# A change to a kernel

A Trainium2 kernel in raw Bass. Each change is traced through the code before it is run; then its result is given, and at the end why.

## The inputs

From the reference program:

~~~python
D_MODEL = 2048
BATCH = 1
SEQ = 256
DEPTH = 1
DEC_BATCH = 8
DEC_SEQ = 8
PAST_LEN = 256
PAGE_SIZE = 128
GLA_HEADS = 4
GLA_DK = 128
GLA_DV = 256
GLA_GATE_RANK = 16
GLA_TAU = 16.0
GLA_CHUNK = 64
GLA_WIDTH = GLA_HEADS * GLA_DV
NSA_HEADS = 16
NSA_KV = 4
NSA_GROUP = NSA_HEADS // NSA_KV
NSA_HD = 64
NSA_WIDTH = NSA_HEADS * NSA_HD
CMP_LEN = 32
CMP_STRIDE = 16
CMP_HIDDEN = 2 * NSA_HD
SEL_LEN = 64
SEL_TOPN = 16
WINDOW = 512
Q_BLOCK = 128
ROPE_THETA = 10000.0
MIX_WIDTH = GLA_WIDTH + NSA_WIDTH
D_FF = 5632
LN_EPS = 1e-5
ALPHA = (2.0 * DEPTH) ** 0.25
BETA = (8.0 * DEPTH) ** -0.25
NEG = -1e30
SPLIT_SIZES = (GLA_HEADS * GLA_DK, GLA_HEADS * GLA_DK, GLA_WIDTH, GLA_GATE_RANK, GLA_WIDTH,
               NSA_WIDTH, NSA_KV * NSA_HD, NSA_KV * NSA_HD, NSA_KV * NSA_HD, NSA_KV * NSA_HD,
               NSA_KV * NSA_HD, NSA_KV * NSA_HD, NSA_HEADS * 3)
IN_WIDTH = sum(SPLIT_SIZES)
SPLIT_POINTS = tuple(int(p) for p in np.cumsum(SPLIT_SIZES)[:-1])
~~~

The reference program's inputs, by name, type and shape:

~~~text
x_prompt: float32 [1, 256, 2048]
x_sample: float32 [8, 8, 2048]
cache_cmp_kv: float32 [1, 20, 128, 2, 4, 64]
cache_slc_kv: float32 [1, 20, 128, 2, 4, 64]
cache_win_kv: float32 [1, 8, 256, 2, 4, 64]
state_gla: float32 [1, 8, 4, 128, 256]
page_table: int32 [8, 2]
w_ffn1_in: float32 [1, 2048, 11264]
w_ffn1_out: float32 [1, 5632, 2048]
w_in: float32 [1, 2048, 5696]
w_gla_gate2: float32 [1, 16, 512]
b_gla_gate2: float32 [1, 512]
gla_norm_g: float32 [1, 256]
cmp_pos: float32 [1, 2, 32, 64]
cmp_w1: float32 [1, 2, 2048, 128]
cmp_w2: float32 [1, 2, 128, 64]
w_out: float32 [1, 2048, 2048]
w_ffn2_in: float32 [1, 2048, 11264]
w_ffn2_out: float32 [1, 5632, 2048]
ln_g: float32 [1, 3, 2048]
ln_b: float32 [1, 3, 2048]
~~~

## The kernel

This version passes the check below. Parts that the changes do not touch are left out, as marked.

~~~python
from contextlib import ExitStack
import numpy as np
import concourse.bass as bass
from concourse import mybir
from concourse.alu_op_type import AluOpType as ALU
ACT = mybir.ActivationFunctionType
F32 = mybir.dt.float32
F32R = mybir.dt.float32r
U8 = mybir.dt.uint8
I32 = mybir.dt.int32
AX = mybir.AxisListType
P = 128
D = 2048
KD = D // P
TP, NB, TS = 256, 8, 8
T = TP + NB * TS
PAST, PAGE = 256, 128
# ... lines 18 to 22 left out
GH, DV = 4, 256
NH, KV, G, HD = 16, 4, 4, 64
CL, CS = 32, 16
NC = (TP - CL) // CS + 1
# ... lines 27 to 34 left out
LEVELS = 8
GW = PAST + 16
# ... lines 37 to 39 left out
K_ID, K_MEAN, K_RMS, K_ROT, K_COS, K_SIN = 0, 128, 256, 384, 512, 832
K_RESET, K_CAUSAL, K_CMP, K_NEW, K_SEQ = 1152, 1472, 1984, 2016, 2064
# ... lines 42 to 78 left out
    for lv in range(LEVELS):
# ... lines 80 to 95 left out
        L = Layer()
        L.nc, L.A, L.O, L.ctx = nc, A, O, ctx
        L.scope = ctx
        def sem(name):
            return ctx.enter_context(nc.semaphore(name))
        def sb(name, shape, dt=F32, scope=None):
            return (scope or ctx).enter_context(nc.sbuf_tensor(name, shape, dt))
        L.sem, L.sb = sem, sb
        L.bank = [ctx.enter_context(nc.psum_tensor(f"bank{i}", [P, 512], F32)) for i in range(8)]
        L.cst = sb("cst", [P, K_ALL])
        L.lvl = sb("lvl", [P, LEVELS, T], U8)
        L.ln_gb = sb("ln_gb", [P, 2, 3, KD])
        L.xT = sb("xT", [P, KD, T])
        L.raw = [sb(f"raw{a}", [P, KD * P]) for a in range(2)]
        L.proj = sb("proj", [P, NT, T])
        L.gate = sb("gate", [P, T])
        L.hid = [sb(f"cmp_hid{n}", [P, NB + 1, KV, NC]) for n in range(2)]
        L.cmp_bias = sb("cmp_bias", [P, 2])
        L.table = sb("table", [1, NB * NPG], I32)
        L.loaded = [sem(f"loaded{a}") for a in range(2)]
        L.mixw_loaded = [sem(f"mixw_loaded{a}") for a in range(2)]
        L.hi = [sem(f"hi{a}") for a in range(2)]
        L.split = [sem(f"split{a}") for a in range(2)]
        L.multiplied = [sem(f"multiplied{a}") for a in range(2)]
        L.taken = [sem(f"taken{a}") for a in range(2)]
        L.added = [sem(f"added{a}") for a in range(2)]
        L.hidden_made = sem("hidden_made")
        L.cst_loaded = sem("cst_loaded")
        L.stored = sem("stored")
        L.sum_added = sem("sum_added")
        L.total = L.proj[:, 12]
        L.ln = {x: sem("ln_" + x) for x in ("mean", "centred", "squared", "summed", "root", "scaled",
                                            "shifted", "hi", "lo", "kept")}
        L.sums = 0
        L.n_stored = 0
        L.q = 0
        L.q_own = 0
        L.y = 0
        L.h = 0
# ... lines 135 to 142 left out
                L.v_gla = sb("v_gla", [P, 3, GH * DV], scope=s)
# ... lines 144 to 159 left out
    L.operands = ExitStack()
    L.xh = L.sb("xh_" + when, [P, KD, T], F32R, L.operands)
    L.xl = L.sb("xl_" + when, [P, KD, T], F32R, L.operands)
    L.wh = [L.sb(f"wh{a}_{when}", [P, KD * P], F32R, L.operands) for a in range(2)]
    L.wl = [L.sb(f"wl{a}_{when}", [P, KD * P], F32R, L.operands) for a in range(2)]
class LoadInputs:
    def __init__(self, L):
        self.L = L
# ... lines 168 to 173 left out
        self.turned, self.hi_made, self.bank_free, self.vectors_turned = (
            L.sem("x_" + x) for x in ("turned", "hi_made", "bank_free", "vectors_turned"))
    def sync(self, sp):
        L, A = self.L, self.L.A
# ... lines 178 to 185 left out
        L = self.L
        ident = L.cst[:, K_ID:K_ID + P]
# ... lines 188 to 200 left out
        L = self.L
# ... lines 202 to 213 left out
        L = self.L
# ... lines 215 to 227 left out
def multiply_unit(L, pe, q, a, nk, moving, first_wait=None):
# ... lines 229 to 257 left out
        self.L = L
# ... lines 259 to 261 left out
        self.rows = [flat[:, 11264 + 512 * i:11776 + 512 * i].rearrange("p (k a d) -> p k a d", k=KV, a=2)
                     for i in range(4)]
# ... lines 264 to 267 left out
        self.turned, self.taken, self.hidden, self.acted, self.pos_turned, self.pos_taken = (
            L.sem("blocks_" + x) for x in ("turned", "taken", "hidden", "acted", "pos_turned", "pos_taken"))
        self.biased, self.bias_taken = L.sem("blocks_biased"), L.sem("blocks_bias_taken")
    def load_w1(self, sp, n):
        L = self.L
# ... lines 273 to 276 left out
        L = self.L
# ... lines 278 to 299 left out
        L = self.L
        ident = L.cst[:, K_ID:K_ID + P]
# ... lines 302 to 330 left out
        L = self.L
# ... lines 332 to 348 left out
def ffn(L, name, w_in, w_out, before, side=None):
# ... lines 350 to 354 left out
    scope = ExitStack()
# ... lines 356 to 382 left out
            def _(dve):
                before.vector(dve, lambda a: split_unit(L, dve, q0, a, L.loaded, 16, own0, KD))
                for c in range(CH):
                    with dve.Fori(0 if c else 1, FC) as f:
                        split_pair(L, dve, f + (c * per + q0), L.loaded, 16, f + (c * per + own0), KD)
                    with dve.Fori(0, KD // 2) as n:
                        split_pair(L, dve, n + (c * per + (FC + q0)), L.loaded, 16,
                                   n + (c * per + (FC + own0)), FC)
# ... lines 391 to 492 left out
class LayerNorm:
    def __init__(self, L, n):
        self.L, self.n, self.last = L, n, n == 2
        self.t0 = n * KD
        self.sq, self.z, self.work = L.proj[:, 0:4], L.proj[:, 4:8], L.proj[:, 8:11]
# ... lines 498 to 505 left out
        L, ln, t0, ones = self.L, self.L.ln, self.t0, self.L.cst[:, K_MEAN:K_MEAN + P]
# ... lines 507 to 511 left out
    def scalar(self, act):
        L, ln, t0, n, xT, z = self.L, self.L.ln, self.t0, self.n, self.L.xT, self.z
# ... lines 514 to 519 left out
        for k in range(KD):
# ... lines 521 to 525 left out
            act.activation(out, xT[:, k], ACT.Identity, scale=L.ln_gb[:, 0, n, k:k + 1],
                           bias=L.ln_gb[:, 1, n, k:k + 1]).then_inc(ln["shifted"], 1)
# ... lines 528 to 533 left out
        L, ln, t0, n, xT = self.L, self.L.ln, self.t0, self.n, self.L.xT
# ... lines 535 to 563 left out
def projection(L, before):
# ... lines 565 to 576 left out
    scope = ExitStack()
    with scope:
        w_small = L.sb("w_small", [P, KD, 80], scope=scope)
        cleared = L.sem("w_small_cleared")
        with nc.Block() as block:
# ... lines 582 to 604 left out
            def _(dve):
                dve.memset(w_small[:], 0.0).then_inc(cleared, 1)
                before.vector(dve, lambda a: split_unit(L, dve, q0, a, L.loaded, 16, own0, KD))
                with dve.Fori(1, 12) as i:
                    split_pair(L, dve, i + q0, L.loaded, 16, i + own0, KD)
                with dve.Fori(0, 4) as i:
                    split_pair(L, dve, i + (q0 + 12), q_loaded, 32, i, KD)
                with dve.Fori(0, 6) as i:
                    split_pair(L, dve, i + (q0 + 16), L.loaded, 16, i + (own0 + 12), KD)
            @block.tensor
            def _(pe):
# ... lines 616 to 623 left out
                for k in range(KD):
                    mm = pe.matmul(L.bank[2][0:80, 0:T], w_small[:, k], L.xT[:, k],
                                   start=(k == 0), stop=(k == KD - 1))
                mm.then_inc(small_mult, 1)
            @block.scalar
            def _(act):
                before.scalar(act)
                with act.Fori(0, NP) as i:
                    for a in range(2):
                        act.wait_ge(L.multiplied[a], i + (q0 + 2))
                        act.activation(L.proj[:, bass.ds(i * 2 + a, 1), :],
                                       L.bank[a][:, 0:T].rearrange("p (o t) -> p o t", o=1),
                                       ACT.Copy).then_inc(L.taken[a], 1)
# ... lines 637 to 641 left out
            def _(pool):
                before.gpsimd(pool)
    L.q += NP
    L.q_own += NP - 4
def turn_projection(L):
    nc, A, O, bank, proj = L.nc, L.A, L.O, L.bank, L.proj
    roped = [T_NQ + i for i in range(8)] + [T_KV + i for i in (0, 1, 4, 5, 8, 9)]
    NR = len(roped)
    ident = L.cst[:, K_ID:K_ID + P]
    rotated, by_cos, by_sin, rope_done = (L.sem("rope_" + s) for s in ("rotated", "cos", "sin", "done"))
    turned, turned_out = L.sem("turned"), L.sem("turned_out")
    L.kv_stored = L.sem("kv_stored")
    jobs = [("v", t, n) for t in range(3) for n in range(2)] + \
           [("kv", t, n) for t in range(3) for n in range(3)] + [("g", t, 0) for t in range(3)]
    with ExitStack() as scope:
        xc = L.sb("rope_xc", [P, 2, T], scope=scope)
        xs = L.sb("rope_xs", [P, 2, T], scope=scope)
        with nc.Block() as block:
            @block.tensor
            def _(pe):
# ... lines 662 to 666 left out
                for i, (what, t, n) in enumerate(jobs):
# ... lines 668 to 671 left out
                    rows = P if t < 2 else T - TP
                    b = bank[2 + i % 4]
                    if what == "g":
                        mm = pe.transpose(b[0:rows, 0:48], L.gate[0:48, t * P:t * P + rows],
                                          ident[0:48, 0:48])
                    else:
                        base = (T_GV if what == "v" else T_KV) + 4 * n
                        for j in range(4):
                            mm = pe.transpose(b[0:rows, j * P:(j + 1) * P],
                                              proj[:, base + j, t * P:t * P + rows], ident)
                    mm.then_inc(turned, 1)
            @block.scalar
            def _(act):
                for i, (what, t, n) in enumerate(jobs):
                    act.wait_ge(turned, i + 1)
                    rows = P if t < 2 else T - TP
                    b = bank[2 + i % 4]
                    if what == "g":
                        act.activation(L.gate_tok[0:rows, t], b[0:rows, 0:48], ACT.Copy).then_inc(turned_out, 1)
                    else:
                        to = L.v_gla if what == "v" else L.kv_tok
                        act.activation(to[0:rows, t, n * 512:(n + 1) * 512], b[0:rows, :], ACT.Copy
                                       ).then_inc(turned_out, 1)
            @block.gpsimd
            def _(pool):
                for i, t in enumerate(roped):
                    if i >= 2:
                        pool.wait_ge(rope_done, i - 1)
                    pool.tensor_tensor(xc[:, i % 2], proj[:, t], L.cst[:, K_COS:K_COS + T], ALU.mult
                                       ).then_inc(by_cos, 1)
            @block.vector
            def _(dve):
                for i, t in enumerate(roped):
                    dve.wait_ge(rotated, i + 1)
                    dve.tensor_tensor(xs[:, i % 2], bank[i % 2][:, 0:T], L.cst[:, K_SIN:K_SIN + T],
                                      ALU.mult).then_inc(by_sin, 1)
                    dve.wait_ge(by_sin, i + 1)
                    dve.wait_ge(by_cos, i + 1)
                    dve.tensor_tensor(proj[:, t], xc[:, i % 2], xs[:, i % 2], ALU.add
                                      ).then_inc(rope_done, 1)
            @block.sync
            def _(sp):
                sp.dma_start(O["win_s"][0, :, 0:PAST - TS].rearrange("b r s k d -> b r (s k d)"),
                             A["cache_win_kv"][0, :, TS:PAST].rearrange("b r s k d -> b r (s k d)")
                             ).then_inc(L.stored, 16)
                L.n_stored += 1
                for t in range(3):
                    for n, what in enumerate(("cmp", "slc", "win")):
# ... lines 720 to 724 left out
                        elif what != "win":
                            dst = O[what + "_s"][0].rearrange("b t s k d -> (b t) (s k d)")
                            sp.dma_start(dst, L.kv_tok[0:64, 2, n * 512:(n + 1) * 512]
                                         ).then_inc(L.kv_stored, 16)
                        else:
                            for b in range(NB):
                                dst = O["win_s"][0, b, PAST - TS:PAST].rearrange("t s k d -> t (s k d)")
                                sp.dma_start(dst, L.kv_tok[b * TS:(b + 1) * TS, 2, 1024:1536]
                                             ).then_inc(L.kv_stored, 16)
                sp.wait_ge(L.kv_stored, 16 * (6 + 2 + NB))
class Chain:
    def __init__(self, eng, sem):
        self.eng, self.sem, self.n = eng, sem, 0
    def __call__(self, ins):
        self.n += 1
        ins.then_inc(self.sem, 1)
    def settle(self):
        self.eng.wait_ge(self.sem, self.n)
def gla(L, s):
    nc, A, O, bank, proj = L.nc, L.A, L.O, L.bank, L.proj
    TT = GH * T
    NS = NB * TS
    gw2 = L.sb("gw2", [P, GH * P], scope=s)
# ... lines 748 to 757 stand in the diff
    k = proj[:, T_GK:T_GK + GH]
    ident = L.cst[:, K_ID:K_ID + P]
    w_loaded = L.sem("gla_w_loaded")
    logit, biased, dve_s, act_s, pool_s = (L.sem("gla_" + x) for x in
                                           ("logit", "biased", "dve", "act", "pool"))
    with nc.Block() as block:
        @block.sync
        def _(sp):
            sp.dma_start(gw2[64:80], A["w_gla_gate2"][0]).then_inc(w_loaded, 16)
            with nc.allow_non_contiguous_dma(reason="small vectors, feature-major"):
                sp.dma_start(gb2[:], A["b_gla_gate2"][0].rearrange("(h p) -> p h", p=P)).then_inc(w_loaded, 16)
                sp.dma_start(norm_g[:], A["gla_norm_g"][0].rearrange("(h p) -> p h", p=P)).then_inc(w_loaded, 16)
        @block.tensor
        def _(pe):
            pe.wait_ge(w_loaded, 48)
            for h in range(GH):
                pe.matmul(bank[h][:, 0:T], gw2[64:80, h * P:(h + 1) * P], L.gate[64:80, :],
                          start=True, stop=True).then_inc(logit, 1)
        @block.scalar
        def _(act):
            act.wait_ge(w_loaded, 48)
            for h in range(GH):
# ... lines 780 to 790 stand in the diff
            dve.wait_ge(act_s, 1)
# ... lines 792 to 952 stand in the diff
                if b >= 2:
                    sp.wait_ge(st_made, GH * (b - 1))
                sp.dma_start(s0[b % 2], A["state_gla"][0, b].rearrange("h k v -> k h v")
                             ).then_inc(st_in[b % 2], 16)
                if b >= 1:
                    sp.wait_ge(st_made, GH * b)
                    sp.dma_start(O["gla_s"][0, b - 1].rearrange("h k v -> k h v"), s_new[(b - 1) % 2]
                                 ).then_inc(st_out[(b - 1) % 2], 16)
            sp.wait_ge(st_made, GH * NB)
# ... lines 962 to 985 stand in the diff
                          skip_group_check=True)
                pe.matmul(b[:, P:TP], L.v_gla[:, 0, vc], attx[:, h], start=False, stop=False,
                          skip_group_check=True)
                pe.matmul(b[:, P:TP], L.v_gla[:, 1, vc], att[:, h, P:TP], start=False, stop=False,
# ... lines 990 to 1026 stand in the diff
        def _(act):
            act.wait_ge(nd, GH)
            act.activation(t, v, ACT.Sqrt).then_inc(na, 1)
            act.activation(sq[:], proj[:, T_GR:T_GR + 2 * GH], ACT.Silu).then_inc(silu, 1)
        @block.vector
        def _(dve):
            ch = Chain(dve, nd)
            for h in range(GH):
                ch(dve.tensor_scalar(v[:, h], ms_bank[h][:, 0:T], EPS, None, ALU.add))
            dve.wait_ge(na, 1)
            for step in (lambda: dve.reciprocal(r, t),
                         lambda: dve.tensor_tensor(t, v, r, ALU.mult),
                         lambda: dve.tensor_tensor(t, t, r, ALU.mult),
                         lambda: dve.tensor_scalar(t, t, -0.5, 1.5, ALU.mult, ALU.add),
                         lambda: dve.tensor_tensor(r, r, t, ALU.mult)):
# ... lines 1042 to 1044 left out
            for n in range(2 * GH):
                ch(dve.tensor_tensor(og[:, n], og[:, n], r[:, n // 2], ALU.mult))
            ch.settle()
            dve.wait_ge(silu, 1)
            for n in range(2 * GH):
                ch(dve.scalar_tensor_tensor(out=proj[:, T_OG + n], in0=og[:, n], scalar=norm_g[:, n % 2:n % 2 + 1],
                                            in1=sq[:, n], op0=ALU.mult, op1=ALU.mult))
            ch.settle()
def compress(L, s):
    nc, A, O, bank = L.nc, L.A, L.O, L.bank
    NQ = NB + 1
    LT = CL // 2
    ident = L.cst[:, K_ID:K_ID + P]
    hid, bias = L.hid, L.cmp_bias
    rows = L.sb("cmp_rows", [P, 2, KV, 2, HD], scope=s)
# ... lines 1060 to 1064 left out
    turned, taken, cleared, hidden, acted, k_ready, v_ready, done = (
        L.sem("cmp_" + x) for x in ("turned", "taken", "cleared", "hidden", "acted", "k", "v", "done"))
    with nc.Block() as block:
# ... lines 1068 to 1091 left out
        def _(pe):
            pe.wait_ge(rows_in, 64)
            for n in range(2):
                for kv in range(KV):
                    mm = pe.transpose(bank[n][:, kv * P:(kv + 1) * P],
                                      rows[:, n, kv].rearrange("p a d -> p (a d)"), ident)
                mm.then_inc(turned, 1)
            pe.wait_ge(w_in, 64)
            for n in range(2):
                pe.wait_ge(taken, n + 1)
                for l in range(LT):
                    mm = pe.matmul(bank[4 + n][:, 0:KV * NC], w1[n][:, l],
                                   R[:, n, :, l:l + 8 * (NC - 1) + 1:8], start=(l == 0), stop=(l == LT - 1))
                mm.then_inc(hidden, 1)
            pe.wait_ge(acted, 1)
            for a in range(2):
                mm = pe.matmul(bank[0][a * HD:(a + 1) * HD, 0:NQ * 2 * NC], w2[:, 0], hid[0][:, :, a:KV:2, :],
                               start=True, stop=True)
            mm.then_inc(k_ready, 1)
            pe.wait_ge(acted, 2)
            for b in range(NQ):
                if b >= 2:
                    pe.wait_ge(done, b)
                for kv in range(KV):
                    mm = pe.matmul(bank[6 + b % 2][0:NC, kv * HD:(kv + 1) * HD], hid[1][:, b, kv],
                                   w2[:, 1], start=True, stop=True)
                mm.then_inc(v_ready, 1)
        @block.scalar
        def _(act):
            for n in range(2):
                act.wait_ge(turned, n + 1)
                act.activation(R[:, n].rearrange("p k m -> p (k m)"), bank[n][:], ACT.Copy).then_inc(taken, 1)
            for n in range(2):
                act.wait_ge(hidden, n + 1)
                act.activation(hid[n][:, NB].rearrange("p k n -> p (k n)"), bank[4 + n][:, 0:KV * NC],
                               ACT.Gelu_apprx_tanh, bias=bias[:, n:n + 1]).then_inc(acted, 1)
        @block.vector
        def _(dve):
            dve.memset(L.k_cmp[:], 0.0).then_inc(cleared, 1)
            dve.memset(L.v_small[:], 0.0).then_inc(cleared, 1)
            dve.wait_ge(k_ready, 1)
            dve.wait_ge(cleared, 2)
            dve.tensor_copy(L.k_cmp[:, :, :, 0:NC],
                            bank[0][:, 0:NQ * 2 * NC].rearrange("p (b k n) -> p b k n", b=NQ, k=2)
                            ).then_inc(done, 1)
            for b in range(NQ):
                dve.wait_ge(v_ready, b + 1)
                dve.tensor_copy(L.v_small[0:NC, 2, b], bank[6 + b % 2][0:NC, 0:256]).then_inc(done, 1)
def attention(L, s):
    nc, A, O, bank, proj = L.nc, L.A, L.O, L.bank, L.proj
    mix = proj[:, T_NQ:T_NQ + 8]
    ident = L.cst[:, K_ID:K_ID + P]
    S = [L.sb(f"scores{i}", [P, 2, GW], scope=s) for i in range(2)]
# ... lines 1145 to 1165 left out
    scored, masked, maxed, exped, summed, weighed, turned, taken, out_ready, out_taken, filled = (
        L.sem("att_" + x) for x in ("scored", "masked", "maxed", "exped", "summed", "weighed", "turned",
# ... lines 1168 to 1170 left out
    with nc.Block() as block:
# ... lines 1172 to 1187 left out
        def _(pe):
            def scores(i):
# ... lines 1190 to 1206 left out
                for p in range(2):
# ... lines 1208 to 1213 left out
                    mm = pe.matmul(small[o, 32:48], qT, L.k_cmp[:, b, p], start=True, stop=True)
                mm.then_inc(scored, 1)
            def turn(x):
                if turn_no[x]:
                    pe.wait_ge(taken, 2 * turn_no[x])
                if x < 0:
                    b = -1 - x
                    pe.wait_ge(k_in[b % 2], 64 * (b // 2 + 1))
                    for n in range(2):
                        for p in range(2):
                            for g in range(NPG):
                                mm = pe.transpose(bank[4 + n][:, p * PAST + g * P:p * PAST + (g + 1) * P],
# ... lines 1226 to 1413 left out
    scope = ExitStack()
# ... lines 1415 to 1418 left out
            def _(sp):
                with sp.Fori(0, NP) as n:
                    for a in range(2):
                        sp.wait_ge(L.split[a], n + (q0 + 1))
                        cols = bass.ds(n * (2 * P) + a * P, P)
                        raw = L.raw[a][:].rearrange("p (k n) -> p k n", n=P)
                        sp.dma_start(raw[:, 0:8], gla_rows[:, :, cols]).then_inc(L.mixw_loaded[a], 16)
                        for h in range(2):
                            for half in range(2):
                                sp.dma_start(raw[half * HD:(half + 1) * HD, 8 + 4 * h:12 + 4 * h],
                                             nsa_rows[half, :, h, :, cols]).then_inc(L.mixw_loaded[a], 16)
            @block.scalar
            def _(act):
                for k in range(KD):
                    act.activation(L.xh[:, k], mix_tile(L, k), ACT.Copy).then_inc(hi_made, 1)
                with act.Fori(0, NP) as n:
                    take_parts(L, act, part, n + q0, n + y0, 1.0)
            @block.vector
            def _(dve):
                for k in range(KD):
                    dve.wait_ge(hi_made, k + 1)
                    dve.tensor_tensor(L.xl[:, k], mix_tile(L, k), L.xh[:, k].bitcast(F32), ALU.subtract
                                      ).then_inc(lo_made, 1)
                with dve.Fori(0, NP) as n:
                    split_pair(L, dve, n + q0, L.mixw_loaded, 5 * 16, n, KD)
            @block.tensor
            def _(pe):
                for a in range(2):
                    multiply_unit(L, pe, q0, a, KD, (L.xh, L.xl),
                                  (lambda pe, k: pe.wait_ge(lo_made, k + 1)) if a == 0 else None)
                with pe.Fori(1, NP) as n:
                    for a in range(2):
                        multiply_unit(L, pe, n + q0, a, KD, (L.xh, L.xl))
            @block.gpsimd
            def _(pool):
                add_last_parts(L, pool, part, q0, y0, sums0)
# ... lines 1455 to 1460 left out
    nc, O, bank = L.nc, L.O, L.bank
    turned, taken, y_out = L.sem("y_turned"), L.sem("y_taken"), L.sem("y_out")
    ident = L.cst[:, K_ID:K_ID + P]
    rows = [P, P, T - TP]
# ... lines 1465 to 1468 left out
            def _(pe):
                norm.tensor(pe)
                for c in range(4):
                    norm.ready(pe, 4 * c + 3)
                    for t in range(3):
                        i = 3 * c + t
                        if i >= 4:
                            pe.wait_ge(taken, i - 3)
                        for j in range(4):
                            mm = pe.transpose(bank[4 + i % 4][0:rows[t], j * P:(j + 1) * P],
                                              L.xT[:, 4 * c + j, t * P:t * P + rows[t]], ident)
                        mm.then_inc(turned, 1)
            @block.scalar
            def _(act):
                norm.scalar(act)
            @block.vector
            def _(dve):
                norm.vector(dve, None)
                for i in range(12):
                    c, t = i // 3, i % 3
                    dve.wait_ge(turned, i + 1)
                    dve.tensor_copy(y[t][0:rows[t], c * 512:(c + 1) * 512], bank[4 + i % 4][0:rows[t], :]
                                    ).then_inc(taken, 1)
            @block.sync
            def _(sp):
                for half in range(2):
                    cols = slice(half * (D // 2), (half + 1) * (D // 2))
                    for t in range(3):
                        sp.wait_ge(taken, 6 * half + 4 + t)
                        dst = O["y_p"][0, t * P:(t + 1) * P, cols] if t < 2 else \
                            O["y_s"].rearrange("b t d -> (b t) d")[:, cols]
                        sp.dma_start(dst, y[t][0:rows[t], cols]).then_inc(y_out, 16)
                sp.wait_ge(y_out, 6 * 16)
                sp.wait_ge(L.stored, 16 * L.n_stored)
# ... lines 1503 to 1505 left out
_OUTS = [("y_p", (1, TP, D)), ("y_s", (NB, TS, D)),
# ... lines 1507 to 1510 left out
def kernel(**inputs):
# ... lines 1512 to 1516 left out
    A = {n: nc.dram_tensor("in_" + n, a.shape, mybir.dt.from_np(a.dtype), kind="ExternalInput").ap()
         for n, a in arrays.items()}
    O = {n: nc.dram_tensor("out_" + n, shape, F32, kind="ExternalOutput").ap() for n, shape in _OUTS}
# ... lines 1520 to 1522 left out
~~~

## The check

Each version is built for the chip and then run in the instruction-level simulator with its race detector on. The run must end, and the outputs must be finite and agree with the reference within bounds. A version can fail by a data race, a semaphore race, a deadlock, NaN or inf, wrong values, a read of memory that it has not written, or a refusal by the build. The simulator fills memory that was never written with NaN and refuses most reads of bytes that still belong to an earlier tile.

## Change 1, to the kernel above

~~~diff
--- before.py
+++ after.py
@@ -748,10 +748,13 @@
     gb2 = L.sb("gb2", [P, GH], scope=s)
     norm_g = L.sb("norm_g", [P, 2], scope=s)
     B = L.sb("decay", [P, GH, T], scope=s)
-    EE = L.sb("decay_e", [P, 2, GH, T], scope=s)
-    E, E2 = EE[:, 0], EE[:, 1]
-    three = L.sb("gla_three", [P, 3, GH, T], scope=s)
-    QL, KL, att = three[:, 0], three[:, 1], three[:, 2]
+    D_ = [L.sb(f"decay_diff{i}", [P, GH, T], scope=s) for i in range(2)]
+    E_ = [L.sb(f"decay_e{i}", [P, GH, T], scope=s) for i in range(2)]
+    E = D_[0]
+    sq = L.sb("gla_sq", [P, 2 * GH, T], scope=s)
+    QL = [L.sb("q_level", [P, GH, T], scope=s), sq[:, 0:GH]]
+    KL = [L.sb("k_level", [P, GH, T], scope=s), sq[:, GH:2 * GH]]
+    att = L.sb("gla_att", [P, GH, T], scope=s)
     attx = L.sb("gla_attx", [P, GH, P], scope=s)
     k_tok = L.sb("k_tok", [P, 3, GH * P], scope=s)
     q = proj[:, T_GQ:T_GQ + GH]
@@ -780,11 +783,11 @@
                 act.wait_ge(logit, h + 1)
                 act.activation(B[:, h], bank[h][:, 0:T], ACT.Identity, bias=gb2[:, h:h + 1]).then_inc(biased, 1)
             act.wait_ge(biased, GH)
-            act.activation(E, B[:], ACT.Abs).then_inc(act_s, 1)
+            act.activation(E[:], B[:], ACT.Abs).then_inc(act_s, 1)
             act.wait_ge(act_s, 1)
-            act.activation(E, E, ACT.Exp, scale=-1.0).then_inc(act_s, 1)
+            act.activation(E[:], E[:], ACT.Exp, scale=-1.0).then_inc(act_s, 1)
             act.wait_ge(act_s, 2)
-            act.activation(E, E, ACT.Ln, bias=1.0).then_inc(act_s, 1)
+            act.activation(E[:], E[:], ACT.Ln, bias=1.0).then_inc(act_s, 1)
         @block.vector
         def _(dve):
             dve.wait_ge(biased, GH)
@@ -792,161 +795,151 @@
             dve.tensor_scalar(B[:], B[:], 0.0, None, ALU.min).then_inc(dve_s, 1)
             dve.wait_ge(act_s, 3)
             dve.wait_ge(dve_s, 1)
-            dve.tensor_tensor(B[:], B[:], E, ALU.subtract).then_inc(dve_s, 1)
+            dve.tensor_tensor(B[:], B[:], E[:], ALU.subtract).then_inc(dve_s, 1)
             dve.wait_ge(dve_s, 2)
-            dve.tensor_scalar(E, B[:], 1.0 / 16.0, None, ALU.mult).then_inc(dve_s, 1)
+            dve.tensor_scalar(E[:], B[:], 1.0 / 16.0, None, ALU.mult).then_inc(dve_s, 1)
             dve.wait_ge(dve_s, 3)
             for h in range(GH):
                 dve.tensor_tensor_scan(B[:, h], L.cst[:, K_RESET:K_RESET + T], E[:, h], 0.0,
                                        ALU.mult, ALU.add).then_inc(dve_s, 1)
             dve.tensor_scalar(proj[:, T_GQ:T_GQ + GH], proj[:, T_GQ:T_GQ + GH], P ** -0.5, None, ALU.mult
                               ).then_inc(dve_s, 1)
-    diff, made_e, made_q, made_k, scored, merged = (L.sem("gla_lv_" + x) for x in
-                                                    ("diff", "e", "q", "k", "scored", "merged"))
-    made_abs = L.sem("gla_lv_abs")
-    with nc.Block() as block:
-        @block.vector
-        def _(dve):
-            dve.memset(att, 0.0).then_inc(merged, 1)
-            for lv in range(LEVELS + 1):
-                if lv > 0:
-                    S = 1 << lv
-                    if lv >= 2:
-                        dve.wait_ge(made_e, lv - 1)
-                    if lv <= 6:
-                        v = B[:].rearrange("p h (n s) -> p (h n) s", s=S)
-                        e = E.rearrange("p h (n s) -> p (h n) s", s=S)
-                        r = v[:, :, S // 2 - 1:S // 2].to_broadcast([P, GH * T // S, S])
-                        ins = dve.tensor_tensor(e, v, r, ALU.subtract)
-                    else:
-                        for h in range(GH):
-                            v = B[:, h, 0:TP].rearrange("p (n s) -> p n s", s=S)
-                            e = E[:, h, 0:TP].rearrange("p (n s) -> p n s", s=S)
-                            r = v[:, :, S // 2 - 1:S // 2].to_broadcast([P, TP // S, S])
-                            ins = dve.tensor_tensor(e, v, r, ALU.subtract)
-                    ins.then_inc(diff, 1)
-                    dve.wait_ge(made_e, lv)
-                    if lv >= 1:
-                        dve.wait_ge(scored, GH * lv)
-                    dve.tensor_tensor(QL, q, E2, ALU.mult).then_inc(made_q, 1)
-                for h in range(GH):
-                    dve.wait_ge(scored, GH * lv + h + 1)
-                    b = bank[(GH * lv + h) % 8]
-                    dve.wait_ge(merged, 1 + (GH * lv + h))
-                    if lv == LEVELS:
-                        dve.tensor_copy(attx[:, h], b[:, 0:P]).then_inc(merged, 1)
-                    elif lv <= 3:
-                        dve.copy_predicated(att[:, h, 0:TP], L.lvl[:, lv, 0:TP], b[:, 0:TP])
-                        dve.copy_predicated(att[0:NS, h, TP:T], L.lvl[0:NS, lv, TP:T], b[0:NS, TP:T]
-                                            ).then_inc(merged, 1)
-                    else:
-                        dve.copy_predicated(att[:, h, 0:TP], L.lvl[:, lv, 0:TP], b[:, 0:TP]
-                                            ).then_inc(merged, 1)
-        @block.scalar
-        def _(act):
-            for lv in range(1, LEVELS + 1):
-                act.wait_ge(diff, lv)
-                if lv >= 2:
-                    act.wait_ge(made_q, lv - 1)
-                    act.wait_ge(made_k, lv - 1)
-                act.activation(E, E, ACT.Abs).then_inc(made_abs, 1)
-                act.wait_ge(made_abs, lv)
-                act.activation(E2, E, ACT.Exp, scale=-1.0).then_inc(made_e, 1)
-        @block.gpsimd
-        def _(pool):
-            for lv in range(1, LEVELS + 1):
-                pool.wait_ge(made_e, lv)
-                pool.wait_ge(scored, GH * lv)
-                pool.tensor_tensor(KL, k, E2, ALU.mult).then_inc(made_k, 1)
-        @block.tensor
-        def _(pe):
-            for lv in range(LEVELS + 1):
-                ql, kl = (QL, KL) if lv else (q, k)
-                if lv:
-                    pe.wait_ge(made_q, lv)
-                    pe.wait_ge(made_k, lv)
-                for h in range(GH):
-                    n = GH * lv + h
-                    b = bank[n % 8]
-                    if n >= 8:
-                        pe.wait_ge(merged, 1 + n - 7)
-                    if lv == LEVELS:
-                        mm = pe.matmul(b[:, 0:P], kl[:, h, 0:P], ql[:, h, P:TP], start=True, stop=True)
-                    else:
-                        for t in range(3 if lv <= 3 else 2):
-                            rows = P if t < 2 else NS
-                            c = slice(t * P, t * P + rows)
-                            mm = pe.matmul(b[0:rows, c], kl[:, h, c], ql[:, h, c], start=True, stop=True)
-                    mm.then_inc(scored, 1)
-    decayed, eb_made, q_in, k_out, turned, k_tok_made, o_ready, o_taken = (
-        L.sem("gla_o_" + x) for x in ("decayed", "eb", "q_in", "k_out", "turned", "k_tok", "ready", "taken"))
-    v_made, st_mult, st_made, sp_ready, sp_taken, joined, squared, ms_ready = (
-        L.sem("gla_s_" + x) for x in ("v", "mult", "made", "p_ready", "p_taken", "joined", "squared", "ms"))
+    diff, made_abs, made_e, made_q, made_k, scored, merged = (
+        L.sem("gla_lv_" + x) for x in ("diff", "abs", "e", "q", "k", "scored", "merged"))
+    turned, k_tok_made, o_ready, o_taken, eb_made, q_in = (
+        L.sem("gla_o_" + x) for x in ("turned", "k_tok", "ready", "taken", "eb", "q_in"))
+    k_made, st_mult, st_made, sp_ready, sp_taken, joined, squared, ms_ready = (
+        L.sem("gla_s_" + x) for x in ("k", "mult", "made", "p_ready", "p_taken", "joined", "squared", "ms"))
     st_in = [L.sem(f"state_in{i}") for i in range(2)]
     st_out = [L.sem(f"state_out{i}") for i in range(2)]
     s0 = [L.raw[0][:, i * 1024:(i + 1) * 1024].rearrange("p (h v) -> p h v", h=GH) for i in range(2)]
     s_new = [L.raw[1][:, i * 1024:(i + 1) * 1024].rearrange("p (h v) -> p h v", h=GH) for i in range(2)]
-    v_one = [L.sb(f"v_one{i}", [64, GH * DV], scope=s) for i in range(2)]
-    s_prompt = L.sb("s_prompt", [P, GH, DV], scope=s)
-    last_e = L.sb("last_e", [P, GH, NB], scope=s)
+    k_one = [L.sb(f"k_one{i}", [NS, GH * P], scope=s) for i in range(2)]
+    EB = L.sb("decay_samples", [P, GH, NS], scope=s)
+    QS = L.sb("q_samples", [P, GH, NS], scope=s)
     og = proj[:, T_GV:T_GV + 2 * GH]
-    sq = L.sb("gla_sq", [P, 2 * GH, T], scope=s)
     inter = bank[4]
-    ms_bank = [bank[i] for i in (2, 3, 6, 7)]
+    ms_bank = bank[0:4]
+    s_prompt = D_[1][:].rearrange("p h t -> p (h t)")[:, 0:GH * DV].rearrange("p (h v) -> p h v", h=GH)
+    assert NB == LEVELS
     with nc.Block() as block:
         @block.vector
         def _(dve):
-            for h in range(GH):
-                dve.tensor_tensor(E[:, h, 0:TP], B[:, h, TP - 1:TP].to_broadcast([P, TP]),
-                                  B[:, h, 0:TP], ALU.subtract).then_inc(decayed, 1)
-                v = B[:, h, TP:T].rearrange("p (n s) -> p n s", s=TS)
-                dve.tensor_tensor(E[:, h, TP:T].rearrange("p (n s) -> p n s", s=TS),
-                                  v[:, :, TS - 1:TS].to_broadcast([P, NB, TS]), v, ALU.subtract
-                                  ).then_inc(decayed, 1)
-            dve.wait_ge(eb_made, 1)
-            dve.tensor_tensor(KL, k, E2, ALU.mult).then_inc(k_out, 1)
-            dve.wait_ge(eb_made, 2)
-            dve.tensor_tensor(QL[:, :, TP:T], q[:, :, TP:T], E[:, :, TP:T], ALU.mult).then_inc(q_in, 1)
-            dve.tensor_copy(last_e[:], E[:, :, TP + TS - 1:T:TS]).then_inc(q_in, 1)
-            dve.wait_ge(q_in, 2)
-            for b in range(NB):
-                if b >= 2:
-                    dve.wait_ge(st_mult, GH * (b - 1))
-                dve.tensor_scalar(v_one[b % 2][:], L.v_gla[0:64, 2], L.cst[0:64, K_SEQ + b:K_SEQ + b + 1],
-                                  None, ALU.mult).then_inc(v_made, 1)
+            def difference(n):
+                if n >= 2:
+                    dve.wait_ge(made_e, n - 1)
+                D1 = D_[n % 2]
+                if n == 0:
+                    dve.tensor_tensor(D1[:, :, 0:TP], B[:, :, 0:TP],
+                                      B[:, :, TP - 1:TP].to_broadcast([P, GH, TP]), ALU.subtract)
+                    v, d = (x[:, :, TP:T].rearrange("p h (n s) -> p h n s", s=TS) for x in (B, D1))
+                    ins = dve.tensor_tensor(d, v, v[:, :, :, TS - 1:TS].to_broadcast([P, GH, NB, TS]),
+                                            ALU.subtract)
+                elif n <= 6:
+                    S = 1 << n
+                    v, d = (x[:].rearrange("p h (n s) -> p (h n) s", s=S) for x in (B, D1))
+                    ins = dve.tensor_tensor(d, v, v[:, :, S // 2 - 1:S // 2].to_broadcast([P, GH * T // S, S]),
+                                            ALU.subtract)
+                else:
+                    S = 1 << n
+                    for h in range(GH):
+                        v, d = (x[:, h, 0:TP].rearrange("p (n s) -> p n s", s=S) for x in (B, D1))
+                        ins = dve.tensor_tensor(d, v, v[:, :, S // 2 - 1:S // 2].to_broadcast([P, TP // S, S]),
+                                                ALU.subtract)
+                ins.then_inc(diff, 1)
+            def merge(lv):
+                for h in range(GH):
+                    dve.wait_ge(scored, GH * lv + h + 1)
+                    dve.wait_ge(merged, 1 + GH * lv + h)
+                    b = bank[h]
+                    if lv == LEVELS:
+                        ins = dve.tensor_copy(attx[:, h], b[:, 0:P])
+                    else:
+                        ins = dve.copy_predicated(att[:, h, 0:TP], L.lvl[:, lv, 0:TP], b[:, 0:TP])
+                        if lv <= 3:
+                            ins = dve.copy_predicated(att[0:NS, h, TP:T], L.lvl[0:NS, lv, TP:T],
+                                                      b[0:NS, TP:T])
+                    ins.then_inc(merged, 1)
+            def state(b):
                 if b >= 2:
                     dve.wait_ge(st_out[b % 2], 16 * (b // 2))
                 dve.wait_ge(st_in[b % 2], 16 * (b // 2 + 1))
                 for h in range(GH):
                     dve.wait_ge(st_mult, GH * b + h + 1)
+                    at = (h % 2) * DV
                     dve.scalar_tensor_tensor(out=s_new[b % 2][:, h], in0=s0[b % 2][:, h],
-                                             scalar=last_e[:, h, b:b + 1],
-                                             in1=bank[5 + h % 2][:, 0:DV], op0=ALU.mult, op1=ALU.add
+                                             scalar=EB[:, h, (b + 1) * TS - 1:(b + 1) * TS],
+                                             in1=bank[5 + h // 2][:, at:at + DV], op0=ALU.mult, op1=ALU.add
                                              ).then_inc(st_made, 1)
-            dve.wait_ge(o_taken, 2 * GH)
+            difference(0)
+            difference(1)
+            dve.memset(att[:], 0.0).then_inc(merged, 1)
+            dve.wait_ge(eb_made, 1)
+            dve.tensor_tensor(QS[:], q[:, :, TP:T], EB[:], ALU.mult).then_inc(q_in, 1)
+            for lv in range(1, LEVELS + 1):
+                if lv < LEVELS:
+                    difference(lv + 1)
+                dve.wait_ge(made_e, lv + 1)
+                if lv >= 2:
+                    dve.wait_ge(scored, GH * (lv - 1))
+                dve.tensor_tensor(QL[lv % 2][:], q, E_[lv % 2][:], ALU.mult).then_inc(made_q, 1)
+                merge(lv - 1)
+                if lv >= 2:
+                    state(lv - 2)
+            merge(LEVELS)
+            state(NB - 1)
+            dve.wait_ge(st_mult, GH * NB)
             for n in range(2 * GH):
+                dve.wait_ge(o_taken, n + 1)
                 o = og[:, n, TP:T].rearrange("p (b t) -> p b t", t=TS)
                 dve.tensor_tensor(o, o, inter[:].rearrange("p (b n t) -> p n b t", n=2 * GH, t=TS)[:, n],
                                   ALU.add).then_inc(joined, 1)
         @block.scalar
         def _(act):
-            act.wait_ge(decayed, 2 * GH)
-            act.activation(E2, E, ACT.Exp).then_inc(eb_made, 1)
-            act.wait_ge(eb_made, 1)
-            act.activation(E[:, :, TP:T], B[:, :, TP:T], ACT.Exp).then_inc(eb_made, 1)
-            for t in range(3):
-                rows = P if t < 2 else NS
-                act.wait_ge(turned, t + 1)
-                act.activation(k_tok[0:rows, t], bank[t][0:rows, :], ACT.Copy).then_inc(k_tok_made, 1)
+            def one_sequence(b):
+                if b >= 2:
+                    act.wait_ge(st_mult, GH * (b - 1))
+                act.activation(k_one[b % 2][:], k_tok[0:NS, 2], ACT.Copy,
+                               scale=L.cst[0:NS, K_SEQ + b:K_SEQ + b + 1]).then_inc(k_made, 1)
+            act.activation(EB[:], B[:, :, TP:T], ACT.Exp).then_inc(eb_made, 1)
+            for n in range(LEVELS + 1):
+                act.wait_ge(diff, n + 1)
+                if n >= 2:
+                    act.wait_ge(made_k, n - 1)
+                if n >= 3:
+                    act.wait_ge(made_q, n - 2)
+                act.activation(D_[n % 2][:], D_[n % 2][:], ACT.Abs).then_inc(made_abs, 1)
+                act.wait_ge(made_abs, n + 1)
+                act.activation(E_[n % 2][:], D_[n % 2][:], ACT.Exp, scale=-1.0).then_inc(made_e, 1)
+                if n == 1:
+                    for t in range(3):
+                        rows = P if t < 2 else NS
+                        act.wait_ge(turned, t + 1)
+                        act.activation(k_tok[0:rows, t], bank[5 + t][0:rows, :], ACT.Copy
+                                       ).then_inc(k_tok_made, 1)
+                    act.wait_ge(k_tok_made, 3)
+                if n >= 2:
+                    one_sequence(n - 2)
+            one_sequence(NB - 1)
             for n in range(2 * GH):
                 act.wait_ge(o_ready, n + 1)
                 act.activation(og[:, n], bank[n % 4][:, 0:T], ACT.Copy).then_inc(o_taken, 1)
+            for h in range(GH):
+                act.wait_ge(joined, 2 * h + 2)
+                act.activation(sq[:, 2 * h:2 * h + 2], og[:, 2 * h:2 * h + 2], ACT.Square).then_inc(squared, 1)
             for i in range(2):
                 act.wait_ge(sp_ready, i + 1)
-                act.activation(s_prompt[:, 2 * i:2 * i + 2], bank[i][:].rearrange("p (h v) -> p h v", h=2),
+                act.activation(s_prompt[:, 2 * i:2 * i + 2], bank[5 + i][:].rearrange("p (h v) -> p h v", h=2),
                                ACT.Copy).then_inc(sp_taken, 1)
-            act.wait_ge(joined, 2 * GH)
-            act.activation(sq[:], og, ACT.Square).then_inc(squared, 1)
+        @block.gpsimd
+        def _(pool):
+            for n in range(LEVELS + 1):
+                pool.wait_ge(made_e, n + 1)
+                if n == 2:
+                    pool.wait_ge(turned, 3)
+                if n >= 3:
+                    pool.wait_ge(scored, GH * (n - 1))
+                pool.tensor_tensor(KL[n % 2][:], k, E_[n % 2][:], ALU.mult).then_inc(made_k, 1)
         @block.sync
         def _(sp):
             for b in range(NB):
@@ -962,24 +955,65 @@
             sp.dma_start(O["gla_s"][0, NB - 1].rearrange("h k v -> k h v"), s_new[(NB - 1) % 2]
                          ).then_inc(st_out[(NB - 1) % 2], 16)
             sp.wait_ge(sp_taken, 2)
-            sp.dma_start(O["gla_p"][0, 0].rearrange("h k v -> k h v"), s_prompt[:]).then_inc(L.stored, 16)
+            sp.dma_start(O["gla_p"][0, 0].rearrange("h k v -> k h v"), s_prompt).then_inc(L.stored, 16)
             L.n_stored += 1
             for i in range(2):
                 sp.wait_ge(st_out[i], 16 * NB // 2)
             sp.wait_ge(L.stored, 16 * L.n_stored)
         @block.tensor
         def _(pe):
-            pe.wait_ge(k_out, 1)
+            def scores(lv):
+                ql, kl = (QL[lv % 2], KL[lv % 2]) if lv else (q, k)
+                if lv:
+                    pe.wait_ge(made_q, lv)
+                    pe.wait_ge(made_k, lv + 1)
+                for h in range(GH):
+                    b = bank[h]
+                    if lv:
+                        pe.wait_ge(merged, 1 + GH * (lv - 1) + h + 1)
+                    if lv == LEVELS:
+                        mm = pe.matmul(b[:, 0:P], kl[:, h, 0:P], ql[:, h, P:TP], start=True, stop=True)
+                    else:
+                        for t in range(3 if lv <= 3 else 2):
+                            rows = P if t < 2 else NS
+                            c = slice(t * P, t * P + rows)
+                            mm = pe.matmul(b[0:rows, c], kl[:, h, c], ql[:, h, c], start=True, stop=True)
+                    mm.then_inc(scored, 1)
+            def state(b):
+                pe.wait_ge(st_in[b % 2], 16 * (b // 2 + 1))
+                for n in range(2 * GH):
+                    h, c = n // 2, n % 2
+                    at = (b * 2 * GH + n) * TS
+                    pe.matmul(inter[:, at:at + TS], s0[b % 2][:, h, c * P:(c + 1) * P],
+                              QS[:, h, b * TS:(b + 1) * TS], start=True, stop=True)
+                pe.wait_ge(k_made, b + 1)
+                for h in range(GH):
+                    if b:
+                        pe.wait_ge(st_made, (b - 1) * GH + 2 * (h // 2) + 2)
+                    at = (h % 2) * DV
+                    pe.matmul(bank[5 + h // 2][:, at:at + DV], k_one[b % 2][:, h * P:(h + 1) * P],
+                              L.v_gla[0:NS, 2, h * DV:(h + 1) * DV], start=True, stop=True
+                              ).then_inc(st_mult, 1)
+            scores(0)
+            pe.wait_ge(made_k, 1)
             for t in range(3):
                 rows = P if t < 2 else NS
                 for h in range(GH):
-                    mm = pe.transpose(bank[t][0:rows, h * P:(h + 1) * P], KL[:, h, t * P:t * P + rows], ident)
+                    mm = pe.transpose(bank[5 + t][0:rows, h * P:(h + 1) * P],
+                                      KL[0][:, h, t * P:t * P + rows], ident)
                 mm.then_inc(turned, 1)
-            pe.wait_ge(k_tok_made, 3)
+            pe.wait_ge(q_in, 1)
+            for lv in range(1, LEVELS + 1):
+                scores(lv)
+                if lv == 1:
+                    pe.wait_ge(k_tok_made, 3)
+                state(lv - 1)
             for n in range(2 * GH):
                 h, c = n // 2, n % 2
                 b = bank[n % 4]
                 vc = slice(h * DV + c * P, h * DV + (c + 1) * P)
+                if n == 0:
+                    pe.wait_ge(merged, 1 + GH * (LEVELS + 1))
                 if n >= 4:
                     pe.wait_ge(o_taken, n - 3)
                 pe.matmul(b[:, 0:P], L.v_gla[:, 0, vc], att[:, h, 0:P], start=True, stop=False,
@@ -990,37 +1024,22 @@
                           skip_group_check=True)
                 pe.matmul(b[:, TP:T], L.v_gla[0:NS, 2, vc], att[0:NS, h, TP:T], start=False, stop=True,
                           skip_group_check=True).then_inc(o_ready, 1)
-            pe.wait_ge(q_in, 2)
-            for b in range(NB):
-                pe.wait_ge(st_in[b % 2], 16 * (b // 2 + 1))
-                for n in range(2 * GH):
-                    h, c = n // 2, n % 2
-                    at = (b * 2 * GH + n) * TS
-                    pe.matmul(inter[:, at:at + TS], s0[b % 2][:, h, c * P:(c + 1) * P],
-                              QL[:, h, TP + b * TS:TP + (b + 1) * TS], start=True, stop=True)
-                pe.wait_ge(v_made, b + 1)
-                for h in range(GH):
-                    if b * GH + h >= 2:
-                        pe.wait_ge(st_made, b * GH + h - 1)
-                    pe.matmul(bank[5 + h % 2][:, 0:DV], k_tok[0:NS, 2, h * P:(h + 1) * P],
-                              v_one[b % 2][:, h * DV:(h + 1) * DV], start=True, stop=True
-                              ).then_inc(st_mult, 1)
-            pe.wait_ge(o_taken, 2 * GH)
+            pe.wait_ge(st_made, GH * NB)
             for h in range(GH):
                 for t in range(2):
-                    mm = pe.matmul(bank[h // 2][:, (h % 2) * DV:(h % 2 + 1) * DV],
+                    mm = pe.matmul(bank[5 + h // 2][:, (h % 2) * DV:(h % 2 + 1) * DV],
                                    k_tok[:, t, h * P:(h + 1) * P], L.v_gla[:, t, h * DV:(h + 1) * DV],
                                    start=(t == 0), stop=(t == 1))
                 if h % 2:
                     mm.then_inc(sp_ready, 1)
-            pe.wait_ge(squared, 1)
-            pe.wait_ge(st_made, GH * NB)
+            pe.wait_ge(o_taken, 2 * GH)
             for h in range(GH):
+                pe.wait_ge(squared, h + 1)
                 for c in range(2):
                     mm = pe.matmul(ms_bank[h][:, 0:T], L.cst[:, K_RMS:K_RMS + P], sq[:, 2 * h + c],
                                    start=(c == 0), stop=(c == 1))
             mm.then_inc(ms_ready, 1)
-    v, r, t = QL, KL, att
+    v, r, t = QL[0][:], KL[0][:], att[:]
     nd, na, silu = L.sem("gla_n_dve"), L.sem("gla_n_root"), L.sem("gla_n_silu")
     with nc.Block() as block:
         @block.scalar
~~~

### Trace

1. Hunks in order.
 - Buffers: `EE` and `three` give way to `D_[2]`, `E_[2]`, `QL[2]`, `KL[2]` and `att`. `QL[1]` and `KL[1]` are the halves of `sq`, and `E = D_[0]`.
 - Gate block: `E` becomes `E[:]`.
 - The level block and the output/state block become one. Scores use banks 0-3, `inter` is bank 4, transposes use banks 5-7 and states use banks 5-6. `v_one` gives way to `k_one`, `last_e` to `EB`, and `QS` is new. `s_prompt` lies on `D_[1]`.
 - Semaphores: `k_made` replaces `v_made`; `decayed` and `k_out` go.
 - Tail: prompt states go to banks 5-6, squares go per head, and `ms_bank` is banks 0-3.

2. Space. With T = 320, one [P, 4, T] buffer is 5120 B. Before: 10240 + 15360 + 8192 + 4096 + 128 + 10240 = 48256 B. After: 10240 + 10240 + 10240 + 5120 + 5120 + 5120 + 4096 + 1024 + 1024 = 52224 B. Growth is 3968 B per partition. The total needs declarations that are left out, so it cannot be formed.

3. Differences. `difference(0)` forms B minus its last value in `D_[0]`, over 0:256 and then by samples of 8. Is the sign right? Later `ACT.Abs` and `ACT.Exp` with `scale=-1.0` give exp(-|d|). B is a running sum of non-positive logs, so this equals the former exp(last - B). The sample operand has free dims 4, 8, 8. The Trainium skill gives `tensor_tensor` three 3-D patterns and counts the channels separately, so it fits. At n = 7 and 8 only 0:TP is rewritten; TP:T holds finite values from n = 5 and 6, so `Abs` reads nothing unwritten.

4. Reuse of `D_` and `E_`. `difference(2)` waits `made_e` 1, meaning the Exp of n = 0 has read `D_[0]`; `difference(8)` waits 7, the Exp of n = 6. Act at n = 2 waits `made_k` 1, the only reader of E for n = 0. At n = 5 it waits `made_k` 4 and `made_q` 3, which are the readers of n = 3. At n = 8 it waits 7 and 6, the readers of n = 6. These close.

5. Reuse of `QL` and `KL`. Pool n = 2 overwrites `KL[0]` after `turned` 3, so the transposes have read it. At n = 3 it waits `scored` 8, the scores of levels 0 and 1; at n = 8 it waits 28, levels 0 to 6. DVE level 5 waits `scored` 16, levels 0 to 3, and overwrites `QL[1]` of level 3. PE waits `made_q` lv and `made_k` lv + 1, where the extra one counts n = 0. Closed.

6. Score banks. PE `scores(1)`, h = 0, waits `merged` 2: the memset and the merge of level 0, head 0. `scores(8)`, h = 3, waits 1 + 28 + 4 = 33, the merge of level 7, head 3. DVE head h waits `scored` 4·lv + h + 1. PE then writes a different bank from the one DVE reads. `merged` ends at 1 + 36 = 37, which the output loop waits for. No collision in banks 0-3.

7. Deadlock. DVE at lv = 1 merges level 0, which needs nothing made. PE `state(0)` needs `k_tok_made` 3 (Act n = 1, after `turned`) and `k_made` 1 (Act n = 2, needing `diff` 3, issued at DVE lv = 1, and `made_k` 1). DVE lv = 2 then reaches `state(0)`. Middle: `one_sequence(2)` waits `st_mult` 4, from PE `state(0)`. PE `state(1)` waits `st_made` 2 and 4, from DVE `state(0)` at lv = 2. Last: `one_sequence(7)` waits `st_mult` 24, from `state(5)`; `state(7)` follows. Sync loads b = 2 after `st_made` 4 and stores b = 1 after 8. No cycle.

8. State bank, the new placement. PE runs, for each h, `pe.matmul(bank[5 + h // 2][:, at:at + DV], ...).then_inc(st_mult, 1)` with `at = (h % 2) * DV`. Heads 0 and 1 therefore share bank 5 (columns 0:256 and 256:512), heads 2 and 3 bank 6. The removed code used `bank[5 + h % 2][:, 0:DV]`, so successive heads were in different banks.

9. Across sequences: PE for b = 1, h = 0 and 1, waits `st_made` 2, so both DVE reads of bank 5 for b = 0 are done; h = 2 and 3 wait 4. That direction closes.

10. Within one sequence, may DVE read head 0 while PE writes head 1? DVE `state(b)` waits `st_mult` 4b + 1, which the head 0 matmul alone meets, and then reads `bank[5][:, 0:256]`. The head 1 matmul is next in the PE queue; its wait is `st_made` (b-1)·4 + 2, already met by the previous sequence, and for b = 0 there is none. So it starts writing bank 5, columns 256:512, on the same 128 partitions while DVE may be reading.

11. Does another wait order them? At lv = 2 DVE passes `merge(1)`, which waits `scored` 8, from `scores(1)`; PE issues that before `state(0)`. `st_in` and `st_out` come from DMAs. At the end `merge(8)` waits for `scores(8)`, again before `state(7)`. Nothing DVE waits on lies after the head 1 matmul, and PE does not wait for the head 0 read. The same holds for heads 2 and 3 in bank 6, in all eight sequences.

12. The columns are disjoint, so no byte is shared. The Trainium skill's PSUM page says two engines on one bank and quadrant at once collide even at disjoint columns, and the hardware does not stall. That makes this a PSUM bank conflict. Whether the two overlap in time depends on how late DVE arrives: if merging holds it back past the head 1 matmul, they miss each other on that run, but no line guarantees it.

13. State values. `k_one` is `k_tok[0:NS, 2]` scaled by the sequence mask column; masking k rather than v gives the same product. `EB` at column (b + 1)·8 - 1 is the former `last_e`. `k_one[b % 2]` is rewritten after `st_mult` 4(b - 1), past its reader. `QS` is written before `q_in` 1.

14. Tail. Act writes `sq` squares after `joined`, behind `o_ready`, which follows `scores(7)` on PE, so the `QL[1]` and `KL[1]` reads are over. `s_prompt` overwrites `D_[1]` after the Exp of n = 7, ordered through DVE's `made_e` wait and PE. DVE's join follows `o_taken` n + 1 and `st_mult` 32, past every `inter` write. Prompt matmuls wait `st_made` 32 and signal only after both heads of a bank. `ms_bank` writes follow `o_taken` 8. These close.

15. Weighing. Buffers, counts and values hold. The one open access is step 10: DVE reading one half of bank 5 or 6 while PE may write the other half, with no semaphore between. The likeliest first failure is a PSUM bank conflict reported as a race; what remains for a pass is that DVE always comes late enough, or that only shared bytes are compared.

Verdict before the run: it fails with a data race (chance of passing: 36 in 100).

### Result

The version failed with a data race.

~~~text
PsumBankConflict: PSUM bank conflict (core 0): DVE READ(bank5) and the earlier PE WRITE(bank5) both use PSUM bank 5, partitions 0-31, and nothing orders them: the earlier instruction is PE instruction #8786 and engine DVE is only synchronized with PE instructions through #8785.
Prior Instruction I-4430 :  PE Matmult out=[dt.float32@bank5_set+256:[[512, 128], [1, 256]]] in=[dt.float32@v_gla_set+2304:[[3072, 64], [1, 256]], dt.float32@k_one0_set+128:[[512, 64], [1, 128]]] start_tensor_calc=True stop_tensor_calc=True tile_size=(64, 128) tile_position=(0, 0)  update:S[gla_s_mult]++1
Current Instruction I-3988 : DVE TensorScalarPtr wait:S[gla_s_mult]>=1 out=[dt.float32@raw1_set:[[2048, 128], [1, 256]]] in=[dt.float32@raw0_set:[[2048, 128], [1, 256]], dt.float32@decay_samples_set+7:[[256, 128], [1, 1]], dt.float32@bank5_set:[[512, 128], [1, 256]]] op0=AluOpType.mult reverse0=False op1=AluOpType.add reverse1=False apply_transpose=False is_tensor_scalar_addr=False is_scalar_tensor_tensor=True is_tensor_tensor_scan=False negate_second_output=False  update:S[gla_s_made]++1
~~~

## Trying a fix

Step 10 found it: the DVE read of `bank5` waits `gla_s_mult` >= 1, covering PE #8785, while #8786 writes `bank5_set+256` for head 1. The repair must make DVE wait for both heads of a bank; PE's `st_made` wait already protects the next sequence.

~~~diff
--- before.py
+++ after.py
@@ -866,5 +866,5 @@
                 dve.wait_ge(st_in[b % 2], 16 * (b // 2 + 1))
                 for h in range(GH):
-                    dve.wait_ge(st_mult, GH * b + h + 1)
+                    dve.wait_ge(st_mult, GH * b + 2 * (h // 2) + 2)
                     at = (h % 2) * DV
                     dve.scalar_tensor_tensor(out=s_new[b % 2][:, h], in0=s0[b % 2][:, h],
~~~

DVE now waits 4b + 2 for heads 0 and 1 and 4b + 4 for heads 2 and 3, so each bank's writes end before its first read. PE issues both heads waiting only on the previous sequence's `st_made`, so no cycle arises. No space or increment changes. The remaining risk is a later fault in the merged block that this early stop hid; the other printed banks appear ordered, so a pass is likely. Chance of passing: 88 in 100.

The patched version passed the check.

The run confirms that the longer count orders bank 5 and bank 6 between PE and DVE in the simulator; the patched version was not run on a chip. It cures the fault and keeps the packing, giving up the overlap of a DVE read with the other head's matmul. The forecast's "waiting only on the previous sequence's `st_made`" is false: `st_in` and `k_made` are waited for too, still without a cycle. Its "must make DVE wait" is too strong as well: PE could instead wait for the DVE read of the first head before it issues the second head's matmul into that bank (not tried).

## Why change 1 failed

The Trainium skill's PSUM page gives the rule: two engines on one bank and quadrant must be ordered, disjoint columns included. Before the change `bank[5 + h % 2]` alternated banks, and `pe.wait_ge(st_made, b * GH + h - 1)` held PE's return to a bank until DVE had read it. On a chip (not run) an overlap would raise `PSUM_COLLISION` and mostly corrupt the read; timing decides whether one occurs.

The trace in hindsight. Step 10 decided it and named the very pair of accesses. Step 11 rightly excluded any other ordering: `merge(lv - 1)` waits on scores that PE issues before `state(lv - 2)`, and `merge(LEVELS)` on scores issued before `state(7)`. The failing run settles step 15's doubt: missing order is reported although no byte is shared. The pass of the patched version supports the space, deadlock and value closings in the simulator, and with them the total that step 2 left open on omitted declarations.

To carry over. When results that one engine writes and another reads share a PSUM bank and quadrant, check that every such pair of accesses is ordered, even at disjoint columns: either the read waits for the write into that bank, or the write waits for the read. A count that covers only the matmul whose columns are read does not by itself order the next matmul into the bank.
